# A change to a kernel

A Trainium2 kernel in Tile. Each change is traced through the code before it is run; then its result is given, and at the end why.

## The inputs

From the reference program:

~~~python
D_MODEL = 1024
BATCH = 1
SEQ = 512
DEPTH = 1
MEM_LEN = 256
RMS_EPS = 1e-6
RW_HEADS = 8
RW_HEAD_DIM = 64
RW_WIDTH = RW_HEADS * RW_HEAD_DIM
DECAY_LORA = 64
AAA_LORA = 64
LNX_EPS = 64e-5
L2_EPS = 1e-12
SW_HEADS = 8
SW_KV_HEADS = 2
SW_GROUP = SW_HEADS // SW_KV_HEADS
SW_HEAD_DIM = 64
SW_WIDTH = SW_HEADS * SW_HEAD_DIM
SW_KV_WIDTH = SW_KV_HEADS * SW_HEAD_DIM
WINDOW = 128
BLOCK = 128
ROPE_THETA = 10000.0
NEG_INF = -1e30
X_HEADS = 4
X_HEAD_DIM = 128
X_WIDTH = X_HEADS * X_HEAD_DIM
N_BRANCHES = 3
IN_SPLITS = (RW_WIDTH, RW_WIDTH, RW_WIDTH, DECAY_LORA, AAA_LORA, RW_WIDTH,
             SW_WIDTH, SW_KV_WIDTH, SW_KV_WIDTH, SW_WIDTH,
             X_WIDTH, X_WIDTH,
             N_BRANCHES * D_MODEL)
IN_WIDTH = sum(IN_SPLITS)
N_MEM = 256
A_HEADS = 8
HEAD_DIM = 64
A_WIDTH = A_HEADS * HEAD_DIM
IDX_HEADS = 4
IDX_DIM = 64
TOPK_MAX = 256
Q_BLOCK = 128
B_GROUPS = 8
B_WIDTH = D_MODEL - A_WIDTH
CONV_B_WIDTH = 31
MIX_WIDTH = A_WIDTH + B_WIDTH
D_FF = 2816
def setup_inputs(seed=0):
    out = dict(first_inputs(seed))
    for name, value in second_inputs(seed + 1).items():
        if name != "x":
            out[name + "_2"] = value
    return out
def setup_inputs(seed=0):
    import zlib
    import numpy as np
    out = dict(_drawn_inputs(seed))
    spreads = {}
    factors = {'mem_norm_g': 8.0,
     'w2': 3.443,
     'a0': 2.819,
     'k_k': 3.345,
     'lnx_g': 2.698,
     'lnx_b': 8.0,
     'q_norm_g': 8.0,
     'k_norm_g': 8.0,
     'sinks': 8.0,
     'xq_norm_g': 8.0,
     'xk_norm_g': 8.0,
     'norm_mix_g_2': 3.431,
     'conv_b_b_2': 3.574,
     'ln_b_g_2': 5.698,
     'ln_b_b_2': 7.142,
     'norm_cross_g_2': 8.0,
     'norm_mem_g_2': 8.0,
     'norm_ffn_g_2': 3.988,
     'ffn_conv_b_2': 6.032,
     'norm_final_g_2': 2.952}
    for name, (base, spread) in spreads.items():
        noise = np.random.default_rng([zlib.crc32(name.encode()), seed]).standard_normal(out[name].shape)
        drawn = base * np.exp(spread * noise) if base else spread * noise
        out[name] = __import__('jax').numpy.asarray(drawn.astype(out[name].dtype))
    for name, factor in factors.items():
        out[name] = (out[name] * factor).astype(out[name].dtype)
    return out
~~~

## The kernel

This version passes the check below. Parts that the changes do not touch are left out, as marked.

~~~python
import math
from contextlib import ExitStack
import numpy as np
import concourse.bacc as bacc
import concourse.bass as bass
import concourse.tile as tile
from concourse import mybir
from concourse.bass_utils import run_bass_kernel_spmd
import concourse._compat as _compat
def _quiet(msg, *args, **kwargs):
    pass
_compat.warn_once_per_call_stack = _quiet
# ... lines 13 to 16 left out
OP = mybir.AluOpType
# ... lines 18 to 21 left out
NT = 4
# ... lines 23 to 27 left out
def _constants():
# ... lines 29 to 56 left out
    at, n = {}, 0
    order = [k for k in cols if k not in LATE] + [k for k in cols if k in LATE]
    for k in order:
        at[k] = (n, n + cols[k].shape[1])
        n += cols[k].shape[1]
    return at, np.ascontiguousarray(np.concatenate([cols[k] for k in order], 1))
# ... lines 63 to 65 left out
PCOLS = {}
# ... lines 67 to 104 left out
    for _ in range(n):
# ... lines 106 to 111 left out
class Act:
# ... lines 113 to 116 left out
    def quad(self, q):
        return self.his[q], self.los[q]
class Jobs:
    def __init__(self):
        self.q, self.cur, self.sides, self.every, self.n = [], None, [], 1, 0
    def add(self, *jobs):
        self.q += [list(j) + [None] for j in jobs]
# ... lines 124 to 126 left out
    def load(self, j):
        if j[2] is None:
            j[2] = j[0]() if j[0] else []
# ... lines 130 to 162 left out
    def run(self, until=None):
        while not (until and until()) and self.step() is not None:
            pass
    def weave(self, chain, scale=1.0):
        debt = 0.0
        for w in chain:
            debt += w * scale
            while debt > 0:
                c = self.step()
                if c is None:
                    break
                debt -= c
PASS = 0.64
FILL = 32
class Builder:
    def __init__(self, tc, ins, out, ctx):
        self.tc, self.nc, self.I, self.out, self.ctx = tc, tc.nc, ins, out, ctx
# ... lines 180 to 193 left out
    def setup_1(self):
        nc, I, cp = self.nc, self.I, self.cp
        self.mhalf = cp.tile([128, 16], F32, name="mhalf")
        nc.vector.memset(self.mhalf, -0.5)
        cp.tile([128, FILL], F32, name="fill")
        self.cst = cp.tile([128, NKEEP], F32, name="cst")
        nc.scalar.dma_start(self.cst[:, :128], I["cst"][:, :128])
        self.ident = self.c("ident")
        self.PT = cp.tile([128, PCOLS["w2a2"]], F32, name="par")
# ... lines 203 to 205 left out
        nc, cp, I = self.nc, self.cp, self.I
# ... lines 207 to 227 left out
    def der(self, name, i=0):
        k, _ = self.dvn[name]
        return self.dv[:, k + i:k + i + 1]
    def psum(self, tag, shape=None, bufs=None, dt=F32):
        return self.pm.tile(shape or [128, 512], dt, name="ps_" + tag, tag=tag, bufs=self.PS[tag])
    PS = {"mm": 2, "rw": 2, "yk": 1, "at": 2, "po": 1}
    def small(self, shape, tag, bufs=2, dt=F32):
# ... lines 235 to 243 left out
        self.nc.gpsimd.tensor_tensor(dst, src, e, op=OP.pow)
    t2n = 3
    def weights(self, src, a, b, units, first=None):
        nc = self.nc
        raw = self.wp.tile([128, 2048], F32, name="raw", tag="raw", bufs=2)
# ... lines 249 to 252 left out
        for u in units:
# ... lines 254 to 257 left out
            if first is not None and not res:
                hi, lo = first[:, 0:1024], first[:, 1024:2048]
            else:
                hi = self.wp.tile([128, 1024], F32R, name="whi", tag="whi", bufs=3)
                lo = self.wp.tile([128, 1024], F32R, name="wlo", tag="wlo", bufs=3)
# ... lines 263 to 281 left out
        return self.weights([(0, n, src)], nk, n, [(lambda v, u=u: v[:, u:min(u + 2, nk), :]) for u in range(0, nk, 2)])
    def mm3(self, ps, L, R, first, last):
        mm = self.nc.tensor.matmul
        mm(ps, L[0], R[0], start=first, stop=False)
        mm(ps, L[0], R[1], start=False, stop=False)
        mm(ps, L[1], R[0], start=False, stop=last)
    def projT(self, ps, unit, x):
        for _ in self.projG(ps, unit, x):
            pass
    def projG(self, ps, unit, x):
        hi, lo = unit
# ... lines 293 to 296 left out
    def proj_half(self, pss, units, x, hf):
        sl = slice(256 * hf, 256 * hf + 256)
        for ps, (hi, lo) in zip(pss, units):
# ... lines 300 to 303 left out
    def split(self, hi, lo, src):
        self.nc.scalar.copy(hi, src)
        return self.nc.vector.tensor_tensor(lo, src, hi.bitcast(F32), op=OP.subtract)
    def grow(self, g, eng=None):
        t = self.np.tile([128, 1024], F32, name="grow", tag="grow", bufs=1)
# ... lines 309 to 318 left out
    def normT(self, x, g, hT, tb, tag="at", xs=None):
        return self.norm(x, g, hT, tb, tag, xs)()
    def norm(self, x, g, hT, tb, tag="at", xs=None):
# ... lines 322 to 327 left out
    def norm_turn(self, xs, hT, tb, tag="at"):
        nc = self.nc
        for q in range(2):
# ... lines 331 to 334 left out
            hi, lo = hT.quad(q)
            last = self.split(hi[:, :, tb * 128:(tb + 1) * 128], lo[:, :, tb * 128:(tb + 1) * 128], pv)
        return last
    def rope_tables(self, pool):
# ... lines 339 to 341 left out
        turn = [0]
# ... lines 343 to 375 left out
    def rope_T(self, pool, k0, n, dst):
        nc = self.nc
        for i in range(2):
            ps = self.psum("at")
            ex = pool.tile([128, 512], F32, name="rpx", tag="t2", bufs=self.t2n).rearrange("p (b r n) -> p b r n", b=NT, n=n)
# ... lines 381 to 395 left out
    def sumsq(self, dst, src, rhs, nh, sq, tag="at"):
# ... lines 397 to 399 left out
        ps = self.psum(tag)
# ... lines 401 to 404 left out
    def window_jobs(self, p, hT, y_dram):
        nc, I = self.nc, self.I
        W = I["w_in"][0]
        mm, tr = nc.tensor.matmul, nc.tensor.transpose
        t2 = lambda n: p.tile([128, 512], F32, name=n, tag="t2", bufs=self.t2n)
        ssq = self.cp.tile([128, NT, 10], F32, name="ssq")
        scl = ssq
        S = {}
# ... lines 413 to 422 left out
        def inv_rms(dst, src, n, post=1.0):
# ... lines 424 to 427 left out
        def kv_job(kv):
# ... lines 429 to 431 left out
            kT, V = kV[:, 0, :], kV[:, 1, :].rearrange("p (b d) -> p b d", b=NT)
# ... lines 433 to 445 left out
            rb = self.psum("at")
            ex = t2("kex").rearrange("p (b h d) -> p b h d", b=NT, h=2)
# ... lines 448 to 466 left out
        def attend(tb, j):
            kT, V = S["kV"]
# ... lines 469 to 472 left out
            if j == 0:
                S["po"] = self.psum("po")
                S["st"] = p.tile([128, 6, 8], F32, name="swst", tag="swst", bufs=2)
            po, st = S["po"], S["st"]
# ... lines 477 to 500 left out
            pt = self.psum("at")
# ... lines 502 to 504 left out
            PT = sP[:, 1].rearrange("p (r c t) -> p r c t", r=2, c=2)
# ... lines 506 to 513 left out
            if j == 3:
                on = t2("on").rearrange("p (h d) -> p h d", h=8)
                nc.vector.tensor_tensor(on, po.rearrange("p (h d) -> p h d", h=8),
                                        st[:, 4, :, None].to_broadcast([128, 8, 64]), op=OP.mult)
                pt = self.psum("at")
# ... lines 519 to 551 left out
    def softmax_256(self, p, ps, scale, nb_scale, dst):
        nc = self.nc
        st = p.tile([128, 4, 2], F32, name="smst", tag="smst", bufs=3)
# ... lines 555 to 566 left out
    def cross_jobs(self, p, hT, mT, y_dram):
        nc, I = self.nc, self.I
        W, Wm = I["w_in"][0], I["w_mem_kv"][0]
        mm, tr = nc.tensor.matmul, nc.tensor.transpose
        t2 = lambda n: p.tile([128, 512], F32, name=n, tag="t2", bufs=self.t2n)
# ... lines 572 to 577 left out
        S = {}
# ... lines 579 to 591 left out
        def k_scale(us):
            for u in range(2):
                rb = self.psum("at")
# ... lines 595 to 601 left out
        def v_job(us, q):
# ... lines 603 to 605 left out
            for k in range(4):
                hi, lo = us[k // 2]
                xh, xl = mT[4 * q + k]
                for b in range(2):
                    sl = slice(b * 128, (b + 1) * 128)
# ... lines 611 to 628 left out
        def attend(tb, u):
            kmT, vm = S["k"], S["v"]
            if u == 0:
                S["po"] = self.psum("po")
            po = S["po"]
            ps = self.psum("at")
            pv = ps.rearrange("p (a b) -> p a b", a=2)
            for a in range(2):
                mm(pv[:, a, :], S[u][:, a, tb * 128:(tb + 1) * 128], kmT[:, 2 * u + a, :], start=True, stop=True)
            sP = p.tile([128, 2, 512], F32, name="sP", tag="k4", bufs=self.nk4)
            s = sP[:, 0].rearrange("p (a b) -> p a b", a=2)
            self.softmax_256(p, pv, qsc[:, tb, 2 * u:2 * u + 2], None, s)
            yield 0.8
            pt = self.psum("at")
            for a in range(2):
                for b in range(2):
                    tr(pt[:, (2 * a + b) * 128:(2 * a + b + 1) * 128], s[:, a, b * 128:(b + 1) * 128], self.ident)
            PT = sP[:, 1].rearrange("p (a b t) -> p a b t", a=2, b=2)
            nc.scalar.copy(PT.rearrange("p a b t -> p (a b t)"), pt)
            yield 0.4
            for a in range(2):
                h = 2 * u + a
                for b in range(2):
                    mm(po[:, h * 128:(h + 1) * 128], vm[:, b, h * 128:(h + 1) * 128], PT[:, a, b, :],
                       start=b == 0, stop=b == 1)
            if u:
                self.y_out(p, po, y_dram[1], tb)
            yield 0.8
        kv = [((lambda u=u: self.cols(Wm, 256 * u, 256)), (lambda us, u=u: k_job(us, u))) for u in range(2)]
# ... lines 658 to 661 left out
        return kv, qs, [b for _, b in att]
    def shift_mix(self, dst, ps, i):
        self.nc.scalar.activation(dst, ps, AF.Copy, scale=self.der("omu", i))
        self.nc.vector.scalar_tensor_tensor(dst[:, 1:512], ps[:, 0:511], self.par("mu_rkv", i), dst[:, 1:512],
                                            op0=OP.mult, op1=OP.add)
    def rwkv_in(self, hT, j, res, first=False):
        W = self.I["w_in"][0]
        def job(us, i, n, ps=None):
# ... lines 670 to 679 left out
        if first:
            def shared(us):
                pss = self.first
# ... lines 683 to 687 left out
                yield from job(None, 0, "rm", pss[1])
            return [(lambda: self.cols(W, 1536, 128) + self.cols(W, 128 * j, 128), shared)] + \
                self.rwkv_in(hT, j, res)[1:]
        return [((lambda i=i: self.cols(W, 512 * i + 128 * j, 128)), (lambda us, i=i, n=n: job(us, i, n)))
                for i, n in enumerate(("rm", "km", "vm"))]
    def rwkv_pair(self, p, j, lwla, rkv, y_dram):
        nc = self.nc
        mm, tr, V = nc.tensor.matmul, nc.tensor.transpose, nc.vector
# ... lines 696 to 699 left out
        ch = slice(j * 128, (j + 1) * 128)
        half = (slice(0, 64), slice(64, 128))
        keep = self.tc.keep_in_program_order
        ps, pa = self.psum("rw"), self.psum("rw")
# ... lines 704 to 709 left out
        V.tensor_scalar(th, th, 1.0, None, op0=OP.add)
# ... lines 711 to 725 left out
        ps = self.psum("rw")
# ... lines 727 to 733 left out
        pb = self.psum("rw")
        ex = rt("rnx")[:, :512].rearrange("p (b h d) -> p b h d", b=4, h=2)
        nc.scalar.copy(ex, rn[:, 1, :, :, None].to_broadcast([128, 4, 2, 64]))
        for b in range(NT):
            self.tc.keep_in_program_order(tr(pb[:, b * 128:(b + 1) * 128], ex[:, b].rearrange("p h d -> p (h d)"), self.ident))
# ... lines 739 to 748 left out
        V.tensor_scalar(asg, ta, 0.5, 0.5, op0=OP.mult, op1=OP.add)
        V.tensor_tensor(asg, asg, nkk, op=OP.mult)
# ... lines 751 to 754 left out
        V.tensor_tensor(k2, k2, km, op=OP.mult)
# ... lines 756 to 760 left out
        ps = self.psum("rw")
        mm(ps, self.c("bones"), rk, start=True, stop=True)
        bon = p.tile([128, 512], F32, name="bon", tag="bon", bufs=1)
        V.tensor_tensor(bon, ps, vm, op=OP.mult)
# ... lines 765 to 767 left out
        ps = self.psum("rw")
        for w in range(4):
            tr(ps[:, w * 128:(w + 1) * 128], vp[:, w * 128:(w + 1) * 128], self.ident)
        p4 = ps.rearrange("p (w d) -> p w d", w=4)
        nc.scalar.copy(UVe[64:128, :, 0, :], p4[64:128])
        nc.scalar.copy(UVe[0:64, 0:3, 1, :], p4[0:64, 1:4])
        yield 1.0
        ps = self.psum("rw")
        tr(ps[:, 0:128], vp[:, 512:640], self.ident)
        nc.scalar.copy(UVe[0:64, 3, 1, :], ps[0:64, 0:128])
        yield "in"
        BKN = p.tile([128, 8, 128], F32, name="BKN", tag="BKN", bufs=1)
        for q in range(2):
            ps = self.psum("rw")
            for c in range(4):
                tr(ps[:, c * 128:(c + 1) * 128], BK[:, 4 * q + c, :], self.ident)
            nc.scalar.copy(BKN[:, 4 * q:4 * q + 4, :].rearrange("p c d -> p (c d)"), ps)
            yield 1.0
        AN = rc("AN")
        ps = self.psum("rw")
        for q in range(4):
            tr(ps[:, q * 128:(q + 1) * 128], AR[:, q, 0:2].rearrange("p e t -> p (e t)"), self.ident)
        nc.scalar.activation(AN, ps, AF.Copy, scale=-1.0)
        yield 1.0
        AN4 = AN.rearrange("p (q h d) -> p q h d", q=4, h=2)
        S = p.tile([128, 2, 2, 4, 128], F32, name="S", tag="S", bufs=1)
        Sv = S.rearrange("p h a (b e) t -> p h (a b) e t", e=2)
        for qq in range(2):
            pss = [self.psum("rw" if h or not qq else "yk") for h in range(2)]
            for c in range(4):
                q, e = 2 * qq + c // 2, c % 2
                for h in range(2):
                    keep(mm(pss[h][:, c * 128:(c + 1) * 128], BK[half[h], 2 * q + e, :], AR[half[h], q, e::3, :],
                            start=True, stop=True))
            for h in range(2):
                V.tensor_tensor(S[:, h, qq], pss[h].rearrange("p (c t) -> p c t", c=4),
                                self.c("maskS")[:, None, :].to_broadcast([128, 4, 128]), op=OP.mult)
# ... lines 805 to 823 left out
        for m in range(31):
# ... lines 825 to 827 left out
            V.tensor_tensor(t, U32[:np_, 0:a, m:m + 1].to_broadcast([np_, a, w]),
                            L32[m // 16][:np_, m % 16:m % 16 + 1, m + 1:32].to_broadcast([np_, a, w]), op=OP.mult)
# ... lines 830 to 844 left out
        ps = self.psum("rw")
        py = ps[:, :256].rearrange("p (u b) -> p u b", u=8)
# ... lines 847 to 849 left out
        V.tensor_tensor(Y[:, :, 0:32], py, self.c("maskY")[:, None, :].to_broadcast([128, 8, 32]), op=OP.mult)
        yield 1.2
        ps = self.psum("rw")
# ... lines 853 to 858 left out
        for e in range(2):
            ps = self.psum("rw")
# ... lines 861 to 864 left out
            nc.scalar.copy(AR[:, :, 2 + 3 * e, :], pw)
            yield PASS
        G = rc("G")
        ps = self.psum("rw")
# ... lines 869 to 872 left out
        nc.scalar.copy(G, ps)
        yield 1.2
        UG = rc("UG")
        ps = self.psum("rw")
        for q, h, e in units:
            u = 4 * h + q
            mm(ps[half[e], u * 64:(u + 1) * 64], Um[half[e], u, :], G[half[e], u * 64:(u + 1) * 64], start=True, stop=True)
        nc.scalar.copy(UG, ps)
# ... lines 881 to 888 left out
        for c in range(8):
            q, e = divmod(c, 2)
            St, Sn = Sts[c % 2], Sts[1 - c % 2]
            pu = self.psum("rw")[:, 0:128]
# ... lines 893 to 899 left out
            if c < 7:
# ... lines 901 to 903 left out
                for h in range(2):
                    d = slice(64 * h, 64 * h + 64)
# ... lines 906 to 914 left out
            nc.scalar.copy(yv[half[1 - e], q * 128:(q + 1) * 128], pu[half[1 - e]])
# ... lines 916 to 922 left out
        V.tensor_tensor(y8m, y8, gs[:, 1, :, None].to_broadcast([128, 8, 64]), op=OP.subtract)
# ... lines 924 to 928 left out
        V.tensor_tensor(y8m, y8m, gs[:, 3, :, None].to_broadcast([128, 8, 64]), op=OP.mult)
        yield 6.0
        ps = self.psum("rw")
        for q in range(4):
            self.tc.keep_in_program_order(tr(ps[:, q * 128:(q + 1) * 128], ym[:, q * 128:(q + 1) * 128], self.ident))
# ... lines 934 to 938 left out
        V.tensor_tensor(y1, y1, bon, op=OP.add)
        nc.scalar.dma_start(y_dram[2][:, j * 512:(j + 1) * 512], y1)
    def load_y(self, p, src, c0, hT, y):
        nc, V = self.nc, self.nc.vector
        def job(us, u):
# ... lines 944 to 946 left out
            for a in range(2):
                j = 2 * u + a
                t = p.tile([128, 512], F32, name="ysrc", tag="t2", bufs=self.t2n)
# ... lines 950 to 956 left out
                self.split(*y[j], t)
# ... lines 958 to 963 left out
    def gate_job(self, br, ip, hT, dst):
        c0 = 4480 + br * 1024 + ip * 256
        def job(us):
            for a in range(2):
                ps = self.psum("mm")
                yield from self.projG(ps, us[a], hT)
                self.nc.scalar.activation(dst(2 * ip + a), ps, AF.Tanh, scale=0.5)
# ... lines 971 to 989 left out
        V = self.nc.vector
# ... lines 991 to 995 left out
    def mm3T(self, pd, x, us, k0, ks, tbs, nk):
        for tb in tbs:
            sl = slice(tb * 128, (tb + 1) * 128)
            for k in ks:
                hi, lo = us[(k - k0) // 2]
                xh, xl = x[k]
                self.mm3(pd[tb], (xh[:, sl], xl[:, sl]), (hi[:, (k - k0) % 2, :], lo[:, (k - k0) % 2, :]),
                         k == 0, k == nk - 1)
    PD = (("mm", "mm", "at", "at"), ("rw", "rw", "yk", "po"))
    def out_proj(self, W, xT, x, g, hT, load):
# ... lines 1006 to 1011 left out
        def add(tb, hf):
            o = x[tb][:, hf * 512:(hf + 1) * 512]
            nc.vector.tensor_tensor(o, o, pd[tb], op=OP.add)
        for tb in range(NT):
# ... lines 1016 to 1023 left out
        pss, turns = [], []
        with self.tc.manual_schedule(engines={mybir.EngineType.PE}):
            for tb in range(NT):
                self.mm3T(pd, xT, us, 0, (2, 3), (tb,), 8)
                if tb > 1:
                    turns[tb - 2]()
                self.mm3T(pd, xT, us2, 4, (4, 5, 6, 7), (tb,), 8)
                add(tb, 1)
                turns.append(self.norm(x[tb], g, hT, tb))
            units = load()
            for i in range(2):
                pss.append(self.psum("mm"))
                self.proj_half(pss[i:], units[i:i + 1], hT, 0)
                turns[2 + i]()
        self.proj_half(pss, units, hT, 1)
        return pss
    def act_tiles(self, tag, p=None):
        p = p or self.hp
        t = [[p.tile([128, 4, 512], F32R, name=f"{tag}{s}{i}", tag=f"{tag}{s}{i}", bufs=1) for i in range(2)]
             for s in ("hi", "lo")]
        return Act(t[0], t[1], 4)
    def start(self, hT, jobs):
        nc, I = self.nc, self.I
        x = [self.xp.tile([128, 1024], F32, name="x0", tag="x", bufs=4) for _ in range(NT)]
        with self.tc.tile_pool(name="p0", bufs=1, reuse_waits="tile") as p:
            self.np = p
            load = lambda tb: nc.sync.dma_start(x[tb], I["x"][0, tb * 128:(tb + 1) * 128, :])
            load(0)
            g = self.grow(I["norm_g"], nc.scalar)
            load(1)
            self.setup_1()
            xs, E = [None] * NT, mybir.EngineType
            with self.tc.manual_schedule(engines={E.PE, E.Activation, E.DVE}):
# ... lines 1057 to 1062 left out
                jobs.load(jobs.q[0])
                load(2)
                load(3)
                self.norm_turn(xs[1], hT, 1, "rw")
                scaled(2)
                scaled(3)
                self.first = [self.psum("mm") for _ in range(2)]
                for i in range(2):
                    self.proj_half(self.first[i:i + 1], jobs.q[0][2][i:i + 1], hT, 0)
                    self.norm_turn(xs[2 + i], hT, 2 + i, ("at", "rw")[i])
                self.setup_2()
    def block_1(self):
        nc, tc, I = self.nc, self.tc, self.I
# ... lines 1076 to 1082 left out
        jobs = Jobs()
        hT = self.act_tiles("h")
        rkv = [[] for _ in range(4)]
        self.p1 = None
        jobs.add(*self.rwkv_in(hT, 0, rkv[0], True))
        self.start(hT, jobs)
        with tc.tile_pool(name="p1", bufs=1, reuse_waits="tile") as p:
# ... lines 1090 to 1098 left out
            t4 = [p.tile([128, 4, 256], F32R, name="mT2", tag="k4", bufs=self.nk4) for _ in range(4)]
            mT2 = Act(t4[:2], t4[2:], 4)
            mT = Act(None, None, 4)
            def mem_1(us):
                t4 = [self.xp.tile([128, 4, 256], F32R, name="mT", tag="x", bufs=4) for _ in range(4)]
                mT.his, mT.los = t4[:2], t4[2:]
                yield from self.mem_norm(p, I["mem"][0], I["mem_norm_g"][0], mT)
            jobs.q.insert(1, [None, lambda us: self.mem_norm(p, I["mem_2"][0], I["norm_mem_g_2"][0], mT2), None])
            jobs.q.insert(3, [None, mem_1, None])
            jobs.run(lambda: len(rkv[0]) == 3)
# ... lines 1109 to 1111 left out
            y = [Act(None, None, 4) for _ in range(3)]
# ... lines 1113 to 1116 left out
            jobs.add(*kv2, *ckv)
# ... lines 1118 to 1121 left out
            jobs.add((None, ropes), *cq, jobs.aside(catt, self.every[0]), *wproj, jobs.rest())
            jobs.add(jobs.aside(watt, self.every[1]), *zc, *mc, jobs.rest(), *zb, *mb)
            for j in range(4):
                jobs.run(lambda: len(rkv[j]) == 3)
                def chain():
                    for w in self.rwkv_pair(p, j, self.lwla, rkv[j], y_dram):
                        if w == "in":
                            if j < 3:
                                jobs.insert(*self.rwkv_in(hT, j + 1, rkv[j + 1]))
                        else:
                            yield w
                jobs.weave(chain(), self.SCALE[j])
            jobs.run()
# ... lines 1135 to 1141 left out
            def proj_a(pu, ip):
# ... lines 1143 to 1145 left out
                for a in range(2):
# ... lines 1147 to 1151 left out
                    hi, lo = mT1[i]
                    nc.scalar.activation(hi, v, AF.Copy, scale=0.5)
                    nc.vector.scalar_tensor_tensor(lo, v, 0.5, hi.bitcast(F32), op0=OP.mult, op1=OP.subtract)
            jobs.add(*[self.gate_job(0, ip, hT, ga_tile) for ip in range(4)], *za)
            jobs.add(*[((lambda ip=ip: self.proj_units(I["w_proj_a"][0], ip)), (lambda pu, ip=ip: proj_a(pu, ip)))
                       for ip in range(4)])
            jobs.run()
# ... lines 1159 to 1163 left out
    def ring(self, p):
        return p.tile([128, 4, 540], F32R, name="w0", tag="R", bufs=2).rearrange("p a b -> p (a b)")
    def finish_1(self, p, mT):
        nc, I = self.nc, self.I
        x = []
        for tb in range(NT):
# ... lines 1170 to 1175 left out
        hT = self.act_tiles("b", p=p)
        return hT, self.out_proj(I["w_out"][0], mT, x, g, hT, lambda: self.cols(I["w_in_2"][0], 640, 256, self.ring(self.np)))
    def mem_kv_2(self, p, mT):
        nc, I = self.nc, self.I
        S = {}
        def k_job(us, u):
            for a in range(2):
                ps = self.psum("mm")
                yield from self.projG(ps[:, :256], us[a], mT)
                t = p.tile([128, 512], F32R, name="kvt", tag="t2", bufs=self.t2n).rearrange("p (k n) -> p k n", k=2)
                self.split(t[:, 0], t[:, 1], ps[:, :256])
                i = 512 * u + 256 * a
                nc.scalar.dma_start(self.kc_dram.rearrange("p (k n) -> p k n", k=2)[:, :, i:i + 256], t.bitcast(F32))
        def v_job(us, hf, q):
            if q == 0:
                S["pv"] = [self.psum(t) for t in ("mm", "po")]
            for k in range(4):
                hi, lo = us[k // 2]
                xh, xl = mT[4 * q + k]
                for b in range(2):
                    sl = slice(b * 128, (b + 1) * 128)
                    self.mm3(S["pv"][b], (xh[:, sl], xl[:, sl]), (hi[:, k % 2, :], lo[:, k % 2, :]), q + k == 0,
                             q == 1 and k == 3)
                    yield PASS
            if q == 1:
                for b in range(2):
                    t = [p.tile([128, 512], F32R, name="kvt", tag="t2", bufs=self.t2n) if k else
                         self.small([128, 512], "sth", 2, F32R) for k in range(2)]
                    self.split(*t, S["pv"][b])
# ... lines 1205 to 1207 left out
        jobs = [((lambda u=u: self.cols(I["w_k_cross_2"][0], 256 * u, 256)), (lambda us, u=u: k_job(us, u)))
                for u in range(4)]
        jobs += [((lambda hf=hf, q=q: self.rows(I["w_v_cross_2"][0], 4 * q, 4, hf * 512)),
                  (lambda us, hf=hf, q=q: v_job(us, hf, q))) for hf in range(2) for q in range(2)]
        return jobs
    def sparse_in(self, p, hT, pss):
        nc = self.nc
        W = self.I["w_in_2"][0]
        mm, tr, V = nc.tensor.matmul, nc.tensor.transpose, nc.vector
        qiT = []
        for a, ps in enumerate(pss):
# ... lines 1219 to 1221 left out
        ps = self.psum("mm")
# ... lines 1223 to 1227 left out
        pw = self.psum("at")
        for b in range(NT):
            tr(pw[:, 4 * b:4 * b + 4], x[64:68, b * 128:(b + 1) * 128], self.ident[64:68, 64:68])
        V.tensor_scalar(wi.rearrange("p b h -> p (b h)"), pw[:, 0:16], 0.5, None, op0=OP.mult)
        acc = [None] * NT
        a23 = p.tile([128, 1024], F32, name="acc", tag="grow", bufs=1)
        for tb in (1, 2, 3):
            n = (tb + 1) * 128
            A = p.tile([128, n], F32, name="acc1") if tb == 1 else a23[:, 3 * n - 1152:4 * n - 1152]
            acc[tb] = A
            pss = {}
            for h in range(4):
                if h % 2 == 0:
                    for r in range(2):
                        pss[h + r] = self.psum("at")
                    self.scores_pair([pss[h], pss[h + 1]], qiT[h // 2], kiT, tb)
                ps = pss[h]
                rel = p.tile([128, 512], F32, name="rel", tag="t2", bufs=self.t2n)
# ... lines 1246 to 1253 left out
        return acc
    def swap(self, dst, src, d):
        for c in range(0, 128, 2 * d):
            for a, b in ((c, c + d), (c + d, c)):
                self.nc.scalar.dma_start(dst[a:a + d], src[b:b + d])
    def parts(self, p, tags, shapes=(512, 512)):
        return [p.tile([128, n], F32R, name="hl", tag=t, bufs=1)[:, :512] for t, n in zip(tags, shapes)]
    def both_halves(self, kT):
        for t in kT:
            self.nc.sync.dma_start(t[64:128].bitcast(F32), t[0:64].bitcast(F32))
    def scores_pair(self, pss, q, k, tb):
        n = max(256, (tb + 1) * 128)
        for i, (a, b) in enumerate(((0, 0), (0, 1), (1, 0))):
            for r in range(2):
                c = slice(64 * r, 64 * r + 64)
                self.nc.tensor.matmul(pss[r][:, :n], q[a][c, tb * 128:(tb + 1) * 128], k[b][c, :n],
                                      start=i == 0, stop=i == 2)
    def roped_2(self, p, dst, ps, n, rows=None):
        nc, V = self.nc, self.nc.vector
        C2, S2 = self.rot2
        rows = rows or 128
        x = p.tile([128, 512], F32, name="rx2", tag="t2", bufs=self.t2n)
        nc.scalar.copy(x[:rows], ps[:rows])
        pp = self.psum("at")
        nc.tensor.matmul(pp[:n], self.c("perm2")[:n, :n], x[:n], start=True, stop=True)
        V.tensor_tensor(x[:n], x[:n], C2[:n], op=OP.mult)
        t = p.tile([128, 512], F32, name="ry2", tag="t2", bufs=self.t2n)
        V.tensor_tensor(t[:n], pp[:n], S2[:n], op=OP.mult)
        V.tensor_tensor(t[:n], x[:n], t[:n], op=OP.add)
        self.split(dst[0][:n], dst[1][:n], t[:n])
        return x
    def sparse_q(self, p, hT, u, qT):
        def job(us):
            for unit in us:
                ps = self.psum("mm")
                yield from self.projG(ps, unit, hT)
                u = len(qT)
                qT.append(self.parts(p, (("qiT0", "qiT1", "kiT", "dqT")[u], ("ql0", "ql1", "ql2", "u0")[u]),
                                     (512, 543 if u == 3 else 512)))
                self.roped_2(p, qT[-1], ps, 128)
        return (lambda: self.cols(self.I["w_in_2"][0], 256 * u, 256)), job
    def sparse_kv(self, p, hT, kv):
        nc = self.nc
        def job(us):
            ps = self.psum("mm")
            yield from self.projG(ps, us[0], hT)
            kT = self.parts(p, ("dkT", "u1"), (512, 543))
            x = self.roped_2(p, kT, ps, 64)
            self.both_halves(kT)
            pw = self.psum("at")
            for b in range(NT):
                nc.tensor.transpose(pw[:, 64 * b:64 * b + 64], x[64:128, b * 128:(b + 1) * 128], self.ident[64:128, 64:128])
            Vn = p.tile([128, NT, 64], F32, name="dV")
            nc.vector.tensor_copy(Vn.rearrange("p b d -> p (b d)"), pw[:, :256])
            kv.extend((kT, Vn))
            yield PASS
        return (lambda: self.cols(self.I["w_in_2"][0], 512, 128)), job
    def top_rounds(self, p, acc):
        V = self.nc.vector
        for tb in (1, 2, 3):
            n = (tb + 1) * 128
            for i in range(16):
                m = p.tile([128, 8], F32, name="m8", tag="m8", bufs=4)
                V.max(m, acc[tb][:, :n])
# ... lines 1318 to 1388 stand in the diff
        def job(units):
            if i < 2:
                t = p.tile([128, 543], F32, name=f"u{i}", tag=f"u{i}", bufs=1)
                nc.gpsimd.memset(t[:, 0:30], 0.0)
                nc.gpsimd.memset(t[:, 542:543], 0.0)
                self.u.append(t)
            u = self.u[i % 2]
            ua, ug = units
            pg = self.psum("mm")
            yield from self.projG(pg, ug, hT)
            g = self.small([128, 512], "sth", 2)
            nc.scalar.activation(g, pg, AF.Tanh, scale=0.5)
            pa = self.psum("mm")
            yield from self.projG(pa, ua, hT)
            nc.vector.scalar_tensor_tensor(u[:, 30:542], g, 1.0, pa, op0=OP.add, op1=OP.mult)
            d = self.u_dram[i % 2]
            nc.gpsimd.dma_start(d, u)
            R = us[i] = p.tile([128, 4, 540], F32, name="R", tag="R", bufs=2)
            for s in range(4):
                src = bass.AP(tensor=d.tensor, offset=d.offset + s, ap=[[543, 32], [32 * 543, 4], [1, 540]])
                nc.gpsimd.dma_start(R[32 * s:32 * s + 32], src)
        W = self.I["w_in_2"][0]
        return (lambda: self.cols(W, 964 + 128 * i, 128) + self.cols(W, 1476 + 128 * i, 128)), job
    def conv(self, p, i, us, diag, cv):
        nc = self.nc
        def job(_):
            R = us[i]
            ps = self.psum("yk")
            for g in range(8):
                for b in range(4):
                    nc.tensor.matmul(ps[32 * b:32 * b + 32], diag(i)[:, b * 8 + g, :], R[:, b, 4 * g:4 * g + 512],
                                     start=g == 0, stop=g == 7)
                yield 0.94
            if not i % 2:
                self.cvt = p.tile([128, 2, 512], F32, name="cv", tag="nxs", bufs=2)
            c = self.cvt[:, i % 2, :]
            nc.scalar.activation(c, ps, AF.Identity, bias=self.par("cbb", i))
            cv[i] = c
        return None, job
    def conv_weights(self, p):
        t = p.tile([128, 2, 32, 32], F32, name="diag")
        one = self.c("i32")[:, None, :].to_broadcast([128, 32, 32])
        def job(i):
            w = self.par("cbw", 32 * i, 32)[:, :, None].to_broadcast([128, 32, 32])
            self.nc.vector.tensor_tensor(t[:, i % 2], one, w, op=OP.mult)
            yield 0.0
        return (lambda i: t[:, i % 2]), [(None, lambda _, i=i: job(i)) for i in range(4)]
    def conv_out(self, p, cv, mix):
        nc = self.nc
        V, tr = nc.vector, nc.tensor.transpose
        yn, pend = [], []
        y4 = p.tile([128, 4, 540], F32, name="yn", tag="R", bufs=2)
        def normalise(ps, st, tb):
            y = y4[:, tb, :512]
            V.tensor_scalar(y, ps, st[:, 6:7], st[:, 9:10], op0=OP.subtract, op1=OP.mult)
            yn.append(y)
        for tb in range(NT):
            ps = self.psum("yk")
            for i in range(4):
                tr(ps[:, i * 128:(i + 1) * 128], cv[i][:, tb * 128:(tb + 1) * 128], self.ident)
            st = p.tile([128, 12], F32, name="lnst", tag="lnst", bufs=2)
            V.bn_stats(st[:, 0:6], ps)
            V.bn_aggr(st[:, 6:8], st[:, 0:6])
            V.tensor_scalar(st[:, 8:9], st[:, 7:8], EPS, None, op0=OP.add)
            self.rsqrt_any(st[:, 9:10], st[:, 8:9])
            yield 0.5
            if pend:
                normalise(*pend.pop())
            pend.append((ps, st, tb))
        yield 0.5
        normalise(*pend.pop())
        for i in range(4):
            ps = self.psum("yk")
            for tb in range(NT):
                tr(ps[:, tb * 128:(tb + 1) * 128], yn[tb][:, i * 128:(i + 1) * 128], self.ident)
            z = p.tile([128, 512], F32, name="lz", tag="t2", bufs=self.t2n)
            nc.scalar.activation(z, ps, AF.Identity, scale=self.par("lbg", i), bias=self.par("lbb", i))
            th = self.small([128, 512], "sth", 2)
            nc.scalar.activation(th, ps, AF.Tanh, scale=self.der("lbgh", i), bias=self.der("lbbh", i))
            V.scalar_tensor_tensor(z, th, 1.0, z, op0=OP.add, op1=OP.mult)
            hi, lo = mix[4 + i]
            nc.scalar.activation(hi, z, AF.Copy, scale=0.5)
            V.scalar_tensor_tensor(lo, z, 0.5, hi.bitcast(F32), op0=OP.mult, op1=OP.subtract)
            yield 0.5
    def mix_2(self, p, hT, pss):
        W = self.I["w_in_2"][0]
        acc = self.sparse_in(p, hT, pss)
        jobs, us, qT, kv, cv = Jobs(), {}, [], [], [None] * 4
        diag, dj = self.conv_weights(p)
# ... lines 1478 to 1494 stand in the diff
        K, V = [], []
        for k in range(2):
            for res, d, n in ((K, self.kc_dram, "kc"), (V, self.vc_dram, "vc")):
                res.append(p.tile([128, 2048], F32R, name=f"{n}{k}", tag=f"{n}{k}", bufs=1))
                nc.sync.dma_start(res[k].bitcast(F32), d[:, 2048 * k:2048 * k + 2048])
        kc = [t.rearrange("p (a b) -> p a b", a=8) for t in K]
        vc = [t.rearrange("p (a b) -> p a b", a=2) for t in V]
        qc, S = [], {}
        oc = self.act_tiles("h")
        units = [(h, w) for h in range(4) for w in range(2)]
        def queries(u):
            us = self.cols(self.I["w_q_cross_2"][0], 256 * u, 256) if u else pss
            for ps in us:
                if u:
                    unit, ps = ps, self.psum("mm")
                    self.projT(ps, unit, hT)
                q = [p.tile([128, 512], F32R, name="qc" + k, tag="qc" + k, bufs=6) for k in "hl"]
                self.split(*q, ps)
                qc.append(q)
        def scores(h, w):
            ps = self.psum("at")
            pv = ps.rearrange("p (a b) -> p a b", a=2)
            for i in range(2):
                sl = slice((2 * w + i) * 128, (2 * w + i + 1) * 128)
                for d in range(2):
                    self.mm3(pv[:, i, :], [t[:, sl] for t in qc[2 * h + d]], [t[:, 2 * h + d, :] for t in kc], d == 0, d == 1)
            s = S[h, w] = p.tile([128, 2, 256], F32, name="c2s", tag="c2s", bufs=2)
            self.softmax_256(p, pv, 1.0 / 16, None, s)
        def turn(h, w):
            s = S.pop((h, w))
            pt = self.psum("rw")
            for i in range(2):
                for b in range(2):
                    tr(pt[:, (2 * i + b) * 128:(2 * i + b + 1) * 128], s[:, i, b * 128:(b + 1) * 128], self.ident)
            PT = S["PT", h, w] = [p.tile([128, 1024], F32R, name="c2PT", tag="nxs", bufs=2)[:, :512]
                                  .rearrange("p (b i t) -> p b i t", b=2, i=2) for _ in range(2)]
            self.split(*PT, pt.rearrange("p (i b t) -> p b i t", i=2, b=2))
        def values(h, w):
            PT = [t.rearrange("p b i t -> p b (i t)") for t in S.pop(("PT", h, w))]
            po = self.psum("rw")
            for d in range(2):
                i = 2 * h + d
                for b in range(2):
                    self.mm3(po[:, d * 256:(d + 1) * 256], [t[:, b, i * 128:(i + 1) * 128] for t in vc],
                             [t[:, b, :] for t in PT], b == 0, b == 1)
            hi, lo = oc.quad(h // 2)
            sl = slice(256 * w, 256 * w + 256), slice(2 * (h % 2), 2 * (h % 2) + 2)
            self.split(hi[:, sl[1], sl[0]], lo[:, sl[1], sl[0]], po.rearrange("p (d t) -> p d t", d=2))
        queries(0)
        queries(1)
        for n in range(len(units) + 2):
            for k, f in enumerate((scores, turn, values)):
# ... lines 1547 to 1551 left out
    def ffn(self, p, hT, pss, after):
        nc, I = self.nc, self.I
        V = nc.vector
        Wg, Wu, Wd = I["w_gate_2"][0], I["w_up_2"][0], I["w_down_2"][0]
        head = self.act_tiles("h")
        tail = Act(*([p.tile([128, 14, 512], F32R, name="tail" + s)] for s in ("hi", "lo")), 14)
        def act(k):
            return head[k] if k < 8 else tail[k - 8]
        for u in range(11):
            gu = self.cols(Wg, 256 * u, 256) if u else None
            uu = self.cols(Wu, 256 * u, 256)
            for a in range(2):
# ... lines 1564 to 1567 left out
                else:
                    ps = pss[a]
                G = p.tile([128, 514], F32, name="fG", tag="fG", bufs=1)
                nc.gpsimd.memset(G[:, 0:2], 0.0)
                nc.scalar.copy(G[:, 2:514], ps)
                c = p.tile([128, 512], F32, name="fc", tag="fc", bufs=2)
                nc.scalar.activation(c, ps, AF.Identity, scale=self.par("fcw", 44 + k), bias=self.par("fcb", k))
                V.scalar_tensor_tensor(c, G[:, 1:513], self.par("fcw", 22 + k), c, op0=OP.mult, op1=OP.add)
                V.scalar_tensor_tensor(c, G[:, 0:512], self.par("fcw", k), c, op0=OP.mult, op1=OP.add)
# ... lines 1577 to 1582 left out
                hi, lo = act(k)
                self.split(hi, lo, c)
        after, A = after(), {k: act(k) for k in range(22)}
# ... lines 1586 to 1597 left out
    def last_norm(self, p):
        nc, V = self.nc, self.nc.vector
        t = lambda tag: p.tile([128, 2, 1024], F32, name="last", tag=tag, bufs=1)
# ... lines 1601 to 1603 left out
        st = self.small([128, 4, NT], "fst", 1)
        def after(hf, tb):
            c = slice(hf * 512, (hf + 1) * 512)
            x, o = self.x[tb][:, c], (o01, o23)[tb // 2][:, tb % 2, :]
            nc.scalar.activation(gs[:, 1, c], x, AF.Square, accum_out=st[:, hf, tb:tb + 1])
            if hf == 0:
                V.tensor_scalar(st[:, 2, tb:tb + 1], st[:, 0, tb:tb + 1], 1.0 / D, EPS, op0=OP.mult, op1=OP.add)
                V.tensor_tensor(o[:, c], x, gs[:, 0, c], op=OP.mult)
                return
            V.scalar_tensor_tensor(st[:, 2, tb:tb + 1], st[:, 1, tb:tb + 1], 1.0 / D, st[:, 2, tb:tb + 1],
                                   op0=OP.mult, op1=OP.add)
            r = st[:, 3, tb:tb + 1]
            self.rsqrt(r, st[:, 2, tb:tb + 1])
# ... lines 1617 to 1621 left out
    def run(self):
        nc, tc, I = self.nc, self.tc, self.I
        self.wp = self.ctx.enter_context(tc.tile_pool(name="weights", bufs=1, reuse_waits="tile"))
        mT = self.block_1()
        with tc.tile_pool(name="p2", bufs=1, reuse_waits="tile") as p2:
            with tc.tile_pool(name="p2a", bufs=1, reuse_waits="tile") as p:
                self.np, self.t2n = p, self.t2n2
                hT, pss = self.finish_1(p2, mT)
                mix = self.mix_2(p, hT, pss)
                hT = self.act_tiles("b", p=p2)
                g = self.grow(I["norm_cross_g_2"])
                pss = self.out_proj(I["w_out_2"][0], mix, self.x, g, hT, lambda: self.cols(I["w_q_cross_2"][0], 0, 256, self.ring(p)))
            with tc.tile_pool(name="p2b", bufs=1, reuse_waits="tile") as p:
                self.np = p
                oc = self.cross_2(p, hT, pss)
                hT = self.act_tiles("b", p=p2)
                g = self.grow(I["norm_ffn_g_2"])
                pss = self.out_proj(I["w_o_cross_2"][0], oc, self.x, g, hT, lambda: self.cols(
                    I["w_gate_2"][0], 0, 256, p.tile([128, 2048], F32R, name="w0", tag="kc0", bufs=1)))
            with tc.tile_pool(name="p3", bufs=1, reuse_waits="tile") as p:
                self.ffn(p, hT, pss, lambda: self.last_norm(p2))
def build(tc, ins, out):
    with ExitStack() as ctx:
        b = Builder(tc, ins, out, ctx)
        b.xp = ctx.enter_context(tc.tile_pool(name="resid", bufs=1))
        b.run()
# ... lines 1648 to 1657 left out
~~~

## The check

Each version is built for the chip and then run in the instruction-level simulator with its race detector on. The run must end, and the outputs must be finite and agree with the reference within bounds. A version can fail by a data race, a semaphore race, a deadlock, NaN or inf, wrong values, a read of memory that it has not written, or a refusal by the build. The simulator fills memory that was never written with NaN and refuses most reads of bytes that still belong to an earlier tile. Tile gives a tile its slot at its first write; tiles of one tag take their slots in the order in which the code first writes them, while other ready work may be reordered; a deadlock over slots is found when the kernel is built.

## Change 1, to the kernel above

~~~diff
--- before.py
+++ after.py
@@ -1318,71 +1318,78 @@
                 V.match_replace(acc[tb][:, :n], m, acc[tb][:, :n], DEAD)
                 yield 0.12 + 0.0021 * n
             V.tensor_scalar(acc[tb][:, :n], acc[tb][:, :n], -2e38, NEG, op0=OP.is_gt, op1=OP.mult)
-    def sparse_attend(self, p, tbs, acc, qT, kv, mix):
+    def sparse_attend(self, p, g, acc, qT, kv, mix, tags, fill):
         nc = self.nc
         mm, tr, V = nc.tensor.matmul, nc.tensor.transpose, nc.vector
         kT, Vn = kv
         S = {}
-        R = [p.tile([128, 4, 540], F32, name="ds", tag="R", bufs=2), p.tile([128, 4, 512], F32, name="dPT")]
-        ring = lambda k, n: R[k][:, n % 4, :512]
-        turns = [0, 0]
+        if not self.rings:
+            self.rings = [p.tile([128, 4, 540], F32, name="ds", tag="R", bufs=2), p.tile([128, 4, 512], F32, name="dPT")]
+        R = self.rings
+        turns = self.turns
         def slot(k):
             turns[k] += 1
-            return ring(k, turns[k])
-        def scores(tb, h0):
+            return R[k][:, turns[k] % 4, :512]
+        def scores(G, i, h0):
+            tb = G[i]
             n = (tb + 1) * 128
             msk = acc[tb][:, :n] if tb else self.c("swm")[:, 128:256]
-            if h0 == 0:
-                S["st", tb] = p.tile([128, 4, 8], F32, name="dst", tag="dst", bufs=2)
-            st = S["st", tb]
-            pss = [self.psum(t) for t in ("at", "mm")]
-            self.scores_pair(pss, qT[h0 // 2], kT, tb)
-            for h, ps in zip((h0, h0 + 1), pss):
-                s = S[tb, h] = slot(0)
+            if (i, h0) == (0, 0):
+                S["st", G] = p.tile([128, 4, 8], F32, name="dst", tag="dst", bufs=2)
+            st = S["st", G]
+            pss = [self.psum(t) for t in tags]
+            self.scores_pair(pss, qT[2 * g + h0 // 2], kT, tb)
+            for r, ps in enumerate(pss):
+                h = 4 * i + h0 + r
+                s = S[tb, h0 + r] = slot(0)
                 V.tensor_tensor_reduce(s[:, :n], ps[:, :n], msk, 1.0, DEAD, OP.add, OP.max, st[:, 0, h:h + 1])
                 V.tensor_scalar(st[:, 1, h:h + 1], st[:, 0, h:h + 1], -0.125, None, op0=OP.mult)
                 nc.scalar.activation(s[:, :n], s[:, :n], AF.Exp, scale=0.125, bias=st[:, 1, h:h + 1],
                                      accum_out=st[:, 2, h:h + 1])
-            return 0.00334 * n
-        def turn(tb, h0):
+        def turn(G, i, h0):
+            tb = G[i]
             n = (tb + 1) * 128
-            for h in (h0, h0 + 1):
+            for r in range(2):
                 pt = self.psum("rw")
-                s = S.pop((tb, h))
+                s = S.pop((tb, h0 + r))
                 for c in range(tb + 1):
                     tr(pt[:, c * 128:(c + 1) * 128], s[:, c * 128:(c + 1) * 128], self.ident)
-                PT = S["PT", tb, h] = slot(1)
-                (V.tensor_copy if h % 2 else nc.scalar.copy)(PT[:, :n], pt[:, :n])
-            return 0.22 * (tb + 1)
-        def values(tb, h0):
-            if h0 == 0:
+                PT = S["PT", tb, h0 + r] = slot(1)
+                (V.tensor_copy if r else nc.scalar.copy)(PT[:, :n], pt[:, :n])
+            if (i, h0) == (1, 2):
+                st = S["st", G]
+                V.reciprocal(st[:, 3], st[:, 2])
+                ex = S["ex"] = p.tile([128, 512], F32, name="dex", tag="t2", bufs=self.t2n)
+                nc.scalar.copy(ex.rearrange("p (h d) -> p h d", h=8), st[:, 3, :, None].to_broadcast([128, 8, 64]))
+        def values(G, i, h0):
+            tb = G[i]
+            if (i, h0) == (0, 0):
                 S["po"] = self.psum("po")
-            po, st, j = S["po"], S["st", tb], h0 // 2
+            po = S["po"]
+            last = (i, h0) == (1, 2)
+            if last:
+                ex, rb = S.pop("ex"), self.psum("rw")
+                for j in range(4):
+                    tr(rb[:, j * 128:(j + 1) * 128], ex[:, j * 128:(j + 1) * 128], self.ident)
+                nc.scalar.copy(ex, rb)
+            j = 2 * i + h0 // 2
             PT = [S.pop(("PT", tb, h0 + r)) for r in range(2)]
             for c in range(tb + 1):
                 for r in range(2):
                     mm(po[64 * r:64 * r + 64, j * 128:(j + 1) * 128], Vn[:, c, :], PT[r][:, c * 128:(c + 1) * 128],
                        start=c == 0, stop=c == tb)
-            if h0 < 6:
-                return 0.42 * (tb + 1)
-            V.reciprocal(st[:, 3], st[:, 2])
-            ex = p.tile([128, 512], F32, name="dex", tag="t2", bufs=self.t2n)
-            nc.scalar.copy(ex.rearrange("p (h d) -> p h d", h=8), st[:, 3, :, None].to_broadcast([128, 8, 64]))
-            rb = self.psum("rw")
-            for j in range(4):
-                tr(rb[:, j * 128:(j + 1) * 128], ex[:, j * 128:(j + 1) * 128], self.ident)
-            on = p.tile([128, 512], F32, name="don", tag="t2", bufs=self.t2n)
-            nc.scalar.copy(ex, rb)
-            V.tensor_tensor(on, po, ex, op=OP.mult)
-            sl = slice(tb * 128, (tb + 1) * 128)
-            hi, lo = mix.quad(0)
-            self.split(hi[:, :, sl], lo[:, :, sl], on.rearrange("p (j t) -> p j t", j=4))
-            return 0.42 * (tb + 1) + 0.5
-        steps = [(tb, h) for tb in tbs for h in range(0, 8, 2)]
-        for i in range(len(steps) + 2):
+            if last:
+                on = p.tile([128, 512], F32, name="don", tag="t2", bufs=self.t2n)
+                V.tensor_tensor(on, po, ex, op=OP.mult)
+                hi, lo = (t[:, 2 * g:2 * g + 2, :].rearrange("p j (b t) -> p b j t", b=4)[:, G[0]:G[1] + 1:G[1] - G[0]]
+                          for t in mix.quad(0))
+                self.split(hi, lo, on.rearrange("p (b j t) -> p b j t", b=2, j=2))
+        steps = [(G, i, h0) for G in ((0, 3), (1, 2)) for h0 in (0, 2) for i in range(2)]
+        for n in range(len(steps) + 2):
             for k, f in enumerate((scores, turn, values)):
-                if 0 <= i - k < len(steps):
-                    yield f(*steps[i - k])
+                if 0 <= n - k < len(steps):
+                    f(*steps[n - k])
+            yield fill
     t2n2 = 3
     def conv_in(self, p, i, hT, us):
         nc = self.nc
@@ -1478,17 +1485,21 @@
         self.u = []
         ci = [self.conv_in(p, i, hT, us) for i in range(4)]
         co = [self.conv(p, i, us, diag, cv) for i in range(4)]
-        jobs.add(ci[0], dj[0], ci[1], dj[1], co[0], dj[2], ci[2], co[1], dj[3], ci[3], co[2], self.sparse_kv(p, hT, kv),
-                 self.sparse_q(p, hT, 0, qT), co[3], self.sparse_q(p, hT, 1, qT))
+        jobs.add(ci[0], dj[0], ci[1], dj[1], co[0], dj[2], ci[2], co[1], dj[3], self.sparse_kv(p, hT, kv),
+                 self.sparse_q(p, hT, 0, qT), ci[3], co[2], co[3], self.sparse_q(p, hT, 1, qT))
         jobs.weave(self.top_rounds(p, acc), self.SC2[0])
-        jobs.run()
+        jobs.run(lambda: len(jobs.q) <= 2)
         mix = self.act_tiles("h")
-        jobs.add((None, lambda _: self.sparse_attend(p, range(NT), acc, qT, kv, mix)))
+        self.rings, self.turns = [], [0, 0]
+        attend = lambda g, tags, fill: self.sparse_attend(p, g, acc, qT, kv, mix, tags, fill)
         with self.tc.manual_schedule(engines={mybir.EngineType.PE}):
-            jobs.weave(self.conv_out(p, cv, mix), self.SC2[1])
+            jobs.weave(attend(0, ("at", "at"), 1.0), self.SC2[1])
+            jobs.run()
+            jobs.add((None, lambda _: attend(1, ("at", "mm"), 1.0)))
+            jobs.weave(self.conv_out(p, cv, mix), self.SC2[2])
             jobs.run()
         return mix
-    SC2 = (1.3, 18.0)
+    SC2 = (1.3, 1.9, 2.2)
     def cross_2(self, p, hT, pss):
         nc = self.nc
         mm, tr = nc.tensor.matmul, nc.tensor.transpose
~~~

### Trace

1. Diff in order.
- `sparse_attend` takes a head group `g`, `tags` and `fill`. The score/PT rings move to `self.rings` (tag "R" bufs=2, and `dPT`), with counters in `self.turns`.
- `scores`: `st` is one `dst` tile per pair G of token blocks, column `h = 4*i + h0 + r`; PSUM comes from `tags`.
- `turn`: the reciprocal and the `dex` expansion (tag "t2") move here.
- `values`: `rb` ("rw") is transposed before the last matmuls, and the output goes to a strided view of `mix.quad(0)`.
- Each step yields `fill`.
- `mix_2`: `sparse_kv` and `sparse_q 0` now precede `ci[3]` and `co[2]`. `jobs.run` stops at `len(jobs.q) <= 2`. `attend(0)` is woven with the rest under `manual_schedule` of PE, then `attend(1)` with `conv_out`. `SC2` has three entries.

2. Do heads and columns agree? `j = 2*i + h0//2`, and transposing columns 128j of `ex` puts heads 2j and 2j+1 on partitions 0-63 and 64-127. Head column 4i+h0+r equals 2j+r, which is what `po[64*r..., j*128...]` holds. First trip i=0, h0=0: j=0, columns 0 and 1. Last, i=1, h0=2: j=3, columns 6 and 7. They agree.

3. Does the mix view hit the right blocks? For G=(0,3) the slice is 0:4:3, blocks 0 and 3. For (1,2) it is 1:3:1, blocks 1 and 2. The second index is 2g..2g+1, and `qT[2 * g + h0 // 2]` gives the same pair. `on` viewed as b, j, t has b=i and j=h0/2, matching `po`. For g=0 and g=1, all four j and all four blocks are written once each.

4. Ring depth: each step takes two slots of four. `scores` at step n uses two, and `turn` at n+1 reads them after `scores` n+1 has taken the other two. Step n+2 reuses the first pair after that read. The same holds for PT. Sharing between g=0 and g=1 only continues the counter.

5. Tag "u1", bufs=1: `sparse_kv` asks for `("dkT", "u1")` before `ci[3]`, yet `ci[3]` still writes `self.u[1]`, the older u1 tile. Does this lock? The lo write of `kT` must wait until `nc.gpsimd.dma_start(d, u)` of `ci[3]` is done. Does `ci[3]` need anything from that write? Besides its weight tiles ("raw", "whi", "wlo"), which need nothing from it either, it needs "mm", "sth" and a slot of "R". The pending lo write keeps one "t2" tile (`ry2`); `sparse_q` has two others for `rx2` and `ry2`. This section lies outside the manual schedule, so ready work may pass the waiting write. It closes as a delay. `u0` for `qT[3]` comes after `ci[2]`, its last user.

6. Tag "t2" in the attend: `dex` lives from `turn` to the next `values`; between them a job step may bring `rx2` and `ry2`. That makes three, and both are released by `roped_2`'s own operations before `don` is needed. No cycle.

7. PSUM in the attend: "at" 2, "rw" 2, "po" 1. `po` is first written at (0,0) of a pair and released by `V.tensor_tensor(on, po, ex, ...)`, which precedes the next pair's first `values`. `rb` needs an "rw" buffer; the two `pt` of the same step are freed by their copies. These close provided the DVE operations of `scores` can run.

8. Can they run? They write `s = slot(0)`, part of `ds` with tag "R", bufs=2. First writes under that tag go R0, R1, R2, R3, `ds`, then `yn`. R2 takes R0's slot after `co[0]`, and R3 takes R1's after `co[1]`. So `ds` needs R2 or R3 released, meaning the last matmul of `co[2]` or `co[3]`: `R[:, b, 4 * g:4 * g + 512]` at g=7.

9. Where does the printed code leave `co[2]` when the attend starts? The job list ends `ci[3], co[2], co[3], q1`. `jobs.run(lambda: len(jobs.q) <= 2)` tests the length before each step. Does the weave of `top_rounds` already pass this point? Its weights total 16 × (3 × 0.12 + 0.0021 × 1152) ≈ 44.5, times 1.3 ≈ 58. Two `conv` jobs alone take 15, and eight projections of `conv_in` about 41 if each yields eight times 0.64, with kv and q0 on top, so it probably ends before `co[2]`. The body of `step` is left out; but `Jobs` keeps `cur` apart from `q`, which points to a job leaving `q` when it starts. On that reading, q becomes `[co[3], q1]`, length 2, when `co[2]` is taken, and the run stops after its first yield, one group of eight.

10. Hand run on that reading, inside `manual_schedule(engines={PE})`, where PE keeps the written order.
- Step 0: `scores((0,3),0,0)`, four heads' inputs aside, writes two "at" tiles. Both reduces wait for a slot for `ds`.
- The yield of 1.0 times 1.9 gives debt 1.9; three job steps of 0.94 bring it below zero. `co[2]` has issued about groups 1 to 3.
- Step 1: `scores((0,3),1,0)` takes two more "at" tiles. Both buffers are held by step 0, whose only readers are the `tensor_tensor_reduce` operations.
- Those reads wait for `ds`; `ds` waits for group 7 of `co[2]`; group 7 is written after step 1's matmuls on PE. The two wait on each other.

11. Could another slot free it? R3 is read by `co[3]`, later still. Could DVE reordering help? The blocked operation is the only reader of "at". Could PE move group 7 ahead? Not under the manual order. If instead `step` drops a job from `q` at its end, the test fires only when `co[2]` is complete, `ds` has R2's slot and step 1 goes on.

12. Later parts: `yn` is the sixth "R" tile and takes R3's slot after `co[3]` has finished; `ds` keeps the other through `attend(1)`. `conv_out` uses "yk" only, so "at"/"mm" for `attend(1)` are free. Nothing new is read unwritten: `kv` and `qT[0]`, `qT[1]` are filled before the attend, and `qT[2]`, `qT[3]` before `attend(1)`.

13. Weighing: arithmetic, layout and ring reuse hold. The one fault is the stop at two queued jobs, which probably starts the attend while `co[2]` is unfinished and closes a slot cycle over "R", "at" and PE order. It depends on the unprinted `step`, but `cur` beside `q` favours it. A deadlock found at build is forecast, with a fair share left for a pass.

Verdict before the run: it deadlocks (chance of passing: 36 in 100).

### Result

The version deadlocked.

~~~text
DeadlockException: Deadlock detected!
Tile grow_8166 (needed by I-8167, InstDMACopy from kernel.py::309) is waiting for a slot of tag 'grow' (without tag= or offset=, a tile's tag is its name) of pool 'p2a' (bufs=1); all of that tag's slots are held by acc_6650.
Tile whi_8175 (needed by I-8177, InstTensorCopy from kernel.py::269) is waiting for a slot of tag 'whi' (without tag= or offset=, a tile's tag is its name) of pool 'weights' (bufs=3); all of that tag's slots are held by whi_7340, whi_7345, whi_8170.
Tile raw_8296 (needed by I-8297, InstDMACopy from kernel.py::251) is waiting for a slot of tag 'raw' (without tag= or offset=, a tile's tag is its name) of pool 'weights' (bufs=2); all of that tag's slots are held by raw_8168, raw_8208.
Tile ds_7420 (needed by I-7431, InstCustomDveAnt from kernel.py::1345) is waiting for a slot of tag 'R' of pool 'p2a' (bufs=2); all of that tag's slots are held by R_7115, R_7404.
Tile ps_at_7449 (needed by I-7451, InstMatmult from kernel.py::1269) is waiting for a slot of tag 'at' of pool 'psum' (bufs=2); all of that tag's slots are held by ps_at_7423, ps_at_7424.
If the tiles on a line above must be live at the same time, raise bufs= for their tag or give some of them another tag.
  line 1665, in kernel: with tile.TileContext(nc) as tc:
~~~

## Trying a fix

Steps 8 to 10 found it: `ds_7420` waits while `R_7115` and `R_7404` hold tag "R", and `ps_at_7449` waits behind `ps_at_7423` and `ps_at_7424`. The line `len(jobs.q) <= 2` set it off; `co[2]` must be complete before `attend(0)`, leaving `co[3]` for overlap.

~~~diff
--- before.py
+++ after.py
@@ -1489,5 +1489,5 @@
                  self.sparse_q(p, hT, 0, qT), ci[3], co[2], co[3], self.sparse_q(p, hT, 1, qT))
         jobs.weave(self.top_rounds(p, acc), self.SC2[0])
-        jobs.run(lambda: len(jobs.q) <= 2)
+        jobs.run(lambda: len(jobs.q) <= 1)
         mix = self.act_tiles("h")
         self.rings, self.turns = [], [0, 0]
~~~

With one queued job left, `co[3]` has been taken, so all of `co[2]` precedes the manual PE order. Its R slot can go to `ds`, the score reduces run, and "at" turns over. `co[3]` and `sparse_q 1` still weave with `attend(0)`, and `yn` later takes the slot of `co[3]`. The remaining risk is a hidden cycle over "t2" or "at" with `roped_2`, or a wrong value that no earlier run reached. Neither shows in the printed order, so a pass is likely. Chance of passing: 82 in 100.

The patched version passed the check.

The pass confirms that the cycle ends once `co[2]` is finished first; it tests no narrower stop, and the patched version was not run on a chip. The patch cures the fault for the check, giving up the overlap of the rest of `co[2]` with `attend(0)`. "must be complete before `attend(0)`" is too strong: group 7 had to precede step 1's matmuls. "`co[3]` has been taken" rests on the left-out `step`.

## Why change 1 failed

When all of its tag's slots are held, a tile waits at its first write until one of them is released, and inside `manual_schedule` PE keeps the written order; the check's stated rules and the message give the first, and the second is read from the name `manual_schedule` and its `engines` argument and fits the message. PE work in that section that releases such a slot therefore has to be written before matmuls that wait on the slot's next user. Before the change a plain `jobs.run()` finished every convolution before the attend began.

On a chip. The build stops while the instructions are being ordered, so no program exists and nothing reaches a chip.

The trace in hindsight. Steps 8 to 10 decided it, by the true cause. Step 9 rested on the left-out `step`, guessing that a job leaves `q` when it starts; the message and the passing run support it. Its sums recount: 44.5, 58, 15, 41. Step 10 errs only in "four heads' inputs aside": one `scores` call handles two heads, one per entry of `tags`. Step 8 leaves out `w0`, which `ring` gives tag "R" in the same pool before R0, so `yn` is the seventh tile of that tag and not the sixth, as step 12 says; that `ds` must follow R2 or R3 is unaffected. The escape in step 11, that the test fires only when `co[2]` is complete, is settled against. The "u1" wait of step 5 does not appear in the message, and the patched version keeps that job order and passes. No second fault showed.

To carry over. When a job queue is stopped by its remaining length before a section with fixed PE order, check whether the current job is finished. If it still holds a ring slot that the section's first readers need, count the PSUM buffers those readers must free.
